# A change to a kernel

A Trainium2 kernel in raw Bass. Each change is traced through the code before it is run; then its result is given, and at the end why.

## The inputs

From the reference program:

~~~python
D_MODEL = 2048
BATCH = 1
SEQ = 256
DEPTH = 2
N_META = 16
CHUNK = 64
Q_BLOCK = 128
NORM_EPS = 1e-6
A_HEADS = 8
A_HEAD_DIM = 128
A_Q_RANK = 512
A_KV_RANK = 256
IDX_HEADS = 16
IDX_DIM = 64
TOPK_MAX = 256
TOPK_FRAC = 4
B_HEADS = 8
B_HEAD_DIM = 128
CONV_K = 4
C_HEADS = 8
C_QK_DIM = 256
C_V_DIM = 512
ROT_BASE = 10000.0
D_FF = -(-8 * D_MODEL // (3 * 256)) * 256
A_WIDTH = A_HEADS * A_HEAD_DIM
B_WIDTH = B_HEADS * B_HEAD_DIM
HY_IN_SIZES = (A_Q_RANK, A_KV_RANK, IDX_DIM, IDX_HEADS, 3 * B_WIDTH, B_WIDTH, B_HEADS, B_HEADS)
HY_IN_COLS = sum(HY_IN_SIZES)
C_QK_WIDTH = C_HEADS * C_QK_DIM
C_V_WIDTH = C_HEADS * C_V_DIM
RET_IN_SIZES = (C_QK_WIDTH, C_QK_WIDTH, C_V_WIDTH, C_V_WIDTH)
RET_IN_COLS = sum(RET_IN_SIZES)
N_EVEN = (DEPTH + 1) // 2
N_ODD = DEPTH // 2
kernel_name = 'hybrid_dsa_gdn_retention_trunk'
_drawn_inputs = setup_inputs
def setup_inputs(seed: int = 0) -> dict:
    key = jax.random.key(seed)
    keys = iter(jax.random.split(key, 32))
    f32 = jnp.float32
    def normal(shape, scale):
        return jax.random.normal(next(keys), shape, f32) * scale
    def gain(shape):
        return 1.0 + normal(shape, 0.02)
    ne, no = N_EVEN, N_ODD
    a_log = jnp.log(jax.random.uniform(next(keys), (ne, B_HEADS), f32, 1.0, 16.0))
    dt = jnp.exp(jax.random.uniform(next(keys), (ne, B_HEADS), f32,
                                    math.log(1e-3), math.log(1e-1)))
    return {
        'x': normal((BATCH, SEQ, D_MODEL), 1.0),
        'meta_tokens': normal((N_META, D_MODEL), 1.0),
        'mix_norm_pre': gain((DEPTH, D_MODEL)),
        'mix_norm_post': gain((DEPTH, D_MODEL)),
        'ffn_norm_pre': gain((DEPTH, D_MODEL)),
        'ffn_norm_post': gain((DEPTH, D_MODEL)),
        'hy_w_in': normal((ne, D_MODEL, HY_IN_COLS), D_MODEL ** -0.5),
        'dsa_q_norm': gain((ne, A_Q_RANK)),
        'dsa_w_uq': normal((ne, A_Q_RANK, A_WIDTH), A_Q_RANK ** -0.5),
        'dsa_w_qidx': normal((ne, A_Q_RANK, IDX_HEADS * IDX_DIM), A_Q_RANK ** -0.5),
        'dsa_kv_norm': gain((ne, A_KV_RANK)),
        'dsa_w_ukv': normal((ne, A_KV_RANK, 2 * A_WIDTH), A_KV_RANK ** -0.5),
        'dsa_kidx_norm': gain((ne, IDX_DIM)),
        'gdn_conv_w': normal((ne, CONV_K, 3 * B_WIDTH), CONV_K ** -0.5),
        'gdn_a_log': a_log,
        'gdn_dt_bias': dt + jnp.log(-jnp.expm1(-dt)),
        'gdn_o_norm': gain((ne, B_HEAD_DIM)),
        'hy_w_out': normal((ne, A_WIDTH + B_WIDTH, D_MODEL), (A_WIDTH + B_WIDTH) ** -0.5),
        'ret_w_in': normal((no, D_MODEL, RET_IN_COLS), D_MODEL ** -0.5),
        'ret_w_out': normal((no, C_V_WIDTH, D_MODEL), C_V_WIDTH ** -0.5),
        'ffn_w_gate': normal((DEPTH, D_MODEL, D_FF), D_MODEL ** -0.5),
        'ffn_w_up': normal((DEPTH, D_MODEL, D_FF), D_MODEL ** -0.5),
        'ffn_w_down': normal((DEPTH, D_FF, D_MODEL), D_FF ** -0.5),
    }
def setup_inputs(seed=0):
    import zlib
    import numpy as np
    out = dict(_drawn_inputs(seed))
    spreads = {}
    factors = {'ffn_norm_post': 2.968, 'dsa_kv_norm': 4.69, 'gdn_o_norm': 8.0}
    for name, (base, spread) in spreads.items():
        noise = np.random.default_rng([zlib.crc32(name.encode()), seed]).standard_normal(out[name].shape)
        drawn = base * np.exp(spread * noise) if base else spread * noise
        out[name] = jnp.asarray(drawn.astype(out[name].dtype))
    for name, factor in factors.items():
        out[name] = (out[name] * factor).astype(out[name].dtype)
    return out
~~~

## The kernel

This version passes the check below. Parts that the changes do not touch are left out, as marked.

~~~python
from contextlib import ExitStack
import numpy as np
import concourse.bass as bass
from concourse import mybir
F32 = mybir.dt.float32
F32R = mybir.dt.float32r
ACT = mybir.ActivationFunctionType
ALU = mybir.AluOpType
AX = mybir.AxisListType
P = 128
D = 2048
META = 16
SEQ = 256
T = META + SEQ
KC = D // P
DFF = 5632
HEADS = 8
EPS = 1e-6
BLK = [(0, 128), (128, 128), (256, 16)]
ROW = [(0, 128), (128, 256), (384, 272)]
ROWS_W = 656
TOPK = 64
IDX_HEADS = 16
IDX_DIM = 64
CH = 91
NCH = 3
LP = CH * NCH
LEVELS = 7
# ... lines 29 to 36 stand in the diff
TAKEN_EDGE = -3.3e38
def stage_table():
# ... lines 39 to 52 left out
THIRD = ("up0", "ret_in", "up2")
def thirds_upto(stage):
    order = list(stage_table())
    return sum(order.index(name) <= order.index(stage) for name in THIRD)
# ... lines 57 to 82 left out
    table, piece, sig, tile = {}, *dsa_at(HEADS - LAG)[:3]
# ... lines 84 to 96 left out
        piece, sig, tile = piece + 1, sig + 4, tile + 4
    return table, free
LAST_AT, SLOT_FREE = last_table()
class Steps:
    def __init__(self, sem, names):
        self.sem, self.names = sem, names.split()
    def after(self, name, rnd=0):
        return rnd * len(self.names) + (self.names.index(name) + 1)
def trunk(nc, a, out):
    ctx = ExitStack()
    st = stage_table()
    with ctx:
        def sb(name, shape, dt=F32, c=ctx):
            return c.enter_context(nc.sbuf_tensor(name, shape, dt))
        def sem(name):
            return ctx.enter_context(nc.semaphore(name))
# ... lines 113 to 118 left out
        raw = sb("raw", [P, 2, 16 * P])
        w_hi = sb("w_hi", [P, 2, 16 * P], F32R)
        w_lo = sb("w_lo", [P, 2, 16 * P], F32R)
        third_hi = sb("third_hi", [P, 16 * P], F32R)
        with ExitStack() as landing:
            third_raw = sb("third_raw", [P, 16 * P], F32, landing)
        third_lo = sb("third_lo", [P, 16 * P], F32R)
        gains = sb("gains", [P, 8, KC])
        ones = sb("ones", [P, P])
        ident = sb("ident", [P, P])
        sq = sb("sq", [P, 2, T])
        r_pre = sb("r_pre", [P, T])
# ... lines 131 to 138 left out
        with ExitStack() as first:
            y_hi = sb("y_hi", [P, KC, T], F32R, first)
# ... lines 141 to 145 left out
            kidx = sb("kidx", [P, T], F32, first)
            bias = sb("bias", [P, ROWS_W], F32, first)
# ... lines 148 to 170 left out
            top8 = sb("top8", [P, 8], F32, first)
            mx = sb("mx", [P, 3], F32, first)
# ... lines 173 to 180 stand in the diff
            mid_lo = sb("mid_lo", [P, 32 * SEQ], F32R, second)
            ffn_g = sb("ffn_g", [P, 2, T], F32, second)
            ffn_m = sb("ffn_m", [P, 2, T], F32, second)
            rope = sb("rope", [P, 2, T], F32, second)
# ... lines 185 to 190 stand in the diff
        def carve(cursor, shape):
            n = int(np.prod(shape[1:]))
            part = flat[0:shape[0], cursor[0]:cursor[0] + n]
            cursor[0] += n
            assert cursor[0] <= KC * T
            return part if len(shape) == 2 else part.rearrange("p (x y) -> p x y", x=shape[1])
        q_some = [gate[:, 0:2 * P], v_h[:, 1:3, :].rearrange("p c t -> p (c t)")]
# ... lines 198 to 208 left out
        kd = carve(c2, [CH, NCH, P])
        vb = carve(c2, [CH, NCH, P])
        wneg = carve(c2, [P, LP])
        c3 = list(c2)
        gb8 = carve(list(c2), [HEADS, 2, LP])
        qk_sq = carve(list(c2), [P, 2, T])
        q_h = carve(c3, [P, T])
# ... lines 216 to 226 stand in the diff
        BK_SUM, BK_D0, BK_D1, BK_0, BK_1, BK_2, BK_3 = 2, 2, 3, 4, 5, 6, 7
        h_in = [sem(f"h_in{i}") for i in range(4)]
# ... lines 229 to 232 left out
        const1_in = sem("const1_in")
        piece_in = [sem("piece_in0"), sem("piece_in1")]
        hi_ready = sem("hi_ready")
        lo_ready = sem("lo_ready")
        third_in = sem("third_in")
        third_hi_ready = sem("third_hi_ready")
        third_lo_ready = sem("third_lo_ready")
        products = sem("products")
        drained = sem("drained")
        scaled = sem("scaled")
# ... lines 243 to 250 left out
        rooted = sem("rooted")
# ... lines 252 to 257 left out
        LA = Steps(sem("lat_act"), "squared rooted hi_q hi_kv beta_exp exp ln a_exp decayed")
        LP_ = Steps(sem("lat_pe"), "summed index_w columns")
        LV = Steps(sem("lat_dve"), "pairs recip norm_q norm_kv lo shifted dt max abs one packed softplus nea decay "
# ... lines 261 to 263 left out
        scored = sem("scored")
        packed = sem("packed")
# ... lines 266 to 271 stand in the diff
        DV = Steps(sem("dsa_dve"), "scored maxed recips y_lo")
        DA = Steps(sem("dsa_act"), "vt exped probs values turned y_hi")
        GP = Steps(sem("gdn_pe"), "spread scores turned tm0 "
                   + " ".join(f"y{i} z{i} zt{i}" for i in range(1, LEVELS - 1))
                   + f" y{LEVELS - 1} zt{LEVELS - 1} w v0 k0 v1 k1 v2 o2")
        GA = Steps(sem("gdn_act"), "ln rnorm decayed decmat tm0 "
                   + " ".join(f"y{i}" for i in range(1, LEVELS)) + " w vn0 vn1 vn2")
        GV = Steps(sem("gdn_dve"), "select kq kb arg masked mats at0 tt0 rows "
# ... lines 280 to 284 left out
        GG = Steps(sem("gdn_pool"), " ".join(f"lev{i}" for i in range(1, WHOLE)))
        FP = Steps(sem("gate_pe"), "osum")
        FA = Steps(sem("gate_act"), "o ln rnorm y_hi")
# ... lines 288 to 294 stand in the diff
        block = ctx.enter_context(nc.Block())
# ... lines 296 to 304 left out
        FULL = 16 * P
        HALF_W = 8 * P
        def halves(width):
            if width <= HALF_W:
                return [(slice(0, width), 2)]
            return [(slice(0, HALF_W), 1), (slice(HALF_W, width), 1)]
        @block.sync
        def _(sp):
            sp.dma_start(gains[:], a["gains"]).then_inc(gains_in, 16)
            sp.dma_start(raw[:, 0], a["w_latent"][0]).then_inc(piece_in[0], 16)
            for i in range(4):
                sp.dma_start(h[:, 4 * i:4 * i + 4, :], a["x_t"][:, 4 * i:4 * i + 4, :]).then_inc(h_in[i], 16)
                if i == 0:
                    sp.dma_start(ones[:], a["ones"]).then_inc(ones_in, 16)
                if i == 1:
                    sp.dma_start(raw[:, 1], a["w_latent"][1]).then_inc(piece_in[1], 16)
            sp.dma_start(ident[:], a["ident"]).then_inc(const_in, 16)
            sp.dma_start(lat_gain[:, :], a["lat_gain"]).then_inc(const_in, 16)
            sp.dma_start(levels[:], a["levels"]).then_inc(const_in, 16)
            sp.dma_start(upto[:], a["upto"]).then_inc(const_in, 16)
            sp.dma_start(conv_w[:], a["conv_w"]).then_inc(const_in, 16)
            sp.dma_start(decay8[:, 0:2], a["decay8"]).then_inc(const_in, 16)
            sp.dma_start(fold[:], a["fold"]).then_inc(const_in, 16)
            def load(slot, width, src, piece):
                sp.wait_ge(lo_ready, 2 * (piece - 1))
# ... lines 330 to 344 stand in the diff
                    load(s, FULL, a["w_latent"][ds1(2 * i + s)], base + 2 * i + s)
            def load_head(i):
                for s in range(4):
                    load(s % 2, FULL, a["w_heads"][ds1(4 * i + s)], head_at(i)[0] + s)
            def load_dsa(i):
                for s in range(2):
                    load(s, 4 * P, a["w_dsa"][ds1(2 * i + s)], dsa_at(i)[0] + s)
# ... lines 352 to 410 left out
        def _(pe):
            def mm(o, lhs, rhs, start, stop):
                return nc.tensor.matmul(o, lhs, rhs, start=start, stop=stop)
# ... lines 414 to 497 left out
            def fresh_three(stage, norm, t0):
                base = st[stage][0]
                pe.wait_ge(lo_ready, 2 * base + 1)
                for k in range(KC + 2):
# ... lines 502 to 515 left out
                    if n >= 0:
                        if n == 0:
                            pe.wait_ge(third_lo_ready, 2 * THIRD.index(stage) + 2)
                        cut, o = slice(n * P, (n + 1) * P), ps[:, BK_2, t0:T]
# ... lines 520 to 568 left out
            def out_proj(stage, n_sub, n_chunks, width, src_hi, src_lo, t0, norm, ready):
                base, _, tile0 = st[stage]
                def tile(i, s, fresh):
                    for sub in range(n_sub):
                        slot = (n_sub * s + sub) % 2
# ... lines 574 to 607 left out
            def index_pair(i, slot):
                for c in INDEX_AT.get((i, slot), ()) if isinstance(i, int) else ():
# ... lines 610 to 614 left out
                    if c < FOLD0:
                        half = slice(IDX_DIM * (c % 2), IDX_DIM * (c % 2) + IDX_DIM)
                        if c < LAST2:
                            o, q, keys = ps[:, bank, 0:P], q_some[c // 4][half, c // 2 % 2 * P:c // 2 % 2 * P + P], P
                            pe.wait_ge(packed, 4 * (c // 2) + 4)
                        else:
                            o, q, keys = ps[:, bank, 0:T], q_last[half, :], T
# ... lines 622 to 642 left out
            def dsa_kv(i, bank=BK_D0):
# ... lines 644 to 647 left out
                multiply(ps[:, bank, 0:T], 1, 2, 2, lambda k: ckv_hi[:, k, 0:T], lambda k: ckv_lo[:, k, 0:T]
# ... lines 649 to 682 stand in the diff
                pe.wait_ge(DV.sem, DV.after("y_lo", i))
# ... lines 684 to 701 left out
                pe.wait_ge(GV.sem, GV.after("kb", i))
# ... lines 703 to 907 left out
            def columns():
                pe.wait_ge(LV.sem, LV.after("scan2"))
                for w in range(2):
                    for n in range(NCH):
                        c0 = (w * NCH + n) * HEADS
# ... lines 913 to 1026 left out
            def ret_tile(i, s, t0=0, behind=None):
                if isinstance(i, int) and s < 5:
                    pe.wait_ge(lo_ready, 2 * (base + s) + 1)
# ... lines 1030 to 1032 left out
                         behind=behind, piece=base + 12 * i + s).then_inc(products, 1)
            def turn_v(i, j):
# ... lines 1035 to 1042 stand in the diff
                    fresh_three("ret_in", norm, 0)
                    ret_tile(i, 3, 0, sum_behind(norm))
# ... lines 1045 to 1051 left out
                ret_tile(i, 7)
                turn_v(i, 2)
# ... lines 1054 to 1074 stand in the diff
                mm(ps[:, BK_2, 0:SEQ], ones[:], ret_sq[:, 0], True, True).then_inc(RP.sem, 1)
                ret_tile(i, 11, META)
# ... lines 1077 to 1079 left out
            def ready_ret(k):
                if k == 4 * (HEADS - 1):
                    pe.wait_ge(RV.sem, RV.after("y_lo", HEADS - 1))
# ... lines 1083 to 1086 left out
        def _(act):
            def split_hi(nth, width, piece, signals, step=1, parts=(0, 1)):
                if 0 in parts:
                    act.wait_ge(piece_in[piece % 2], 16 * nth)
                for b, (cut, count) in enumerate(halves(width)):
# ... lines 1092 to 1094 left out
                        act.wait_ge(products, signals + step * b)
                    nc.scalar.activation(w_hi[:, piece % 2, cut], raw[:, piece % 2, cut],
# ... lines 1097 to 1108 stand in the diff
                base, sig, _ = st[stage]
                if part is None:
                    act.wait_ge(piece_in[0], 16 * (base // 2 + 3 - thirds_upto(stage)))
                    act.wait_ge(products, sig + 4)
                    for cut, count in halves(FULL):
# ... lines 1114 to 1123 stand in the diff
            def square(norm, k, slot, src, src_ready, ready_at):
                t0 = FROM[norm]
                act.wait_ge(src_ready, ready_at)
                n = KC * norm + k
                if not (isinstance(n, int) and n < 2):
                    act.wait_ge(summed, n - 1)
                apart()
                nc.scalar.activation(sq[:, slot, t0:T], src[:, ds1(k), t0:T], ACT.Square).then_inc(squared, 1)
# ... lines 1132 to 1137 left out
            def take_root(norm, dst):
# ... lines 1139 to 1143 left out
                cut = slice(0, n) if norm % 2 else slice(t0, T)
# ... lines 1145 to 1211 left out
            def split_head(i, s, parts=(0, 1)):
                piece, sig, _, loads = head_at(i)
                w = 4 * P if s == 4 and not (isinstance(i, int) and i < LAG - 1) else FULL
                for p in parts:
                    if p >= len(halves(w)):
                        continue
                    cut, count = halves(w)[p]
# ... lines 1219 to 1245 left out
            for r, (bank, width) in enumerate(((BK_D1, 4 * P), (BK_0, 2 * P), (BK_1, P))):
                last = nc.scalar.activation(kq[:, 1 + r, 0:T], ps[:, bank, 0:T], ACT.Sqrt, scale=1.0 / width,
                                            bias=eps_col[:, 0:1])
# ... lines 1249 to 1277 left out
            def index_pair(i, slot):
                for c in INDEX_AT.get((i, slot), ()) if isinstance(i, int) else ():
# ... lines 1280 to 1285 left out
                    else:
                        keys = P if c < LAST2 else T if c < FOLD0 else 2 * P
# ... lines 1288 to 1304 left out
            def dsa_vt(i, bank=BK_D0):
                act.wait_ge(products, dsa_at(i)[1] + 3)
# ... lines 1307 to 1332 stand in the diff
                nc.scalar.activation(y_hi[:, ds1(i), :], ps[:, BK_D1, 0:T], ACT.Copy).then_inc(DA.sem, 1)
            def gdn_square(i):
                act.wait_ge(CA.sem, CA.after("silu1", i))
                to = kq[:, 2:4, 0:T] if isinstance(i, int) and i == 0 else qk_sq
                nc.scalar.activation(to, qkv[:, 0:2, 0:T], ACT.Square).then_inc(gdn_squared, 1)
# ... lines 1338 to 1609 left out
            def ret_y(i):
                act.wait_ge(RV.sem, RV.after("y", i))
                apart()
                nc.scalar.activation(mid_hi[:, bass.ds(i * 4 * SEQ, 4 * SEQ)],
                                     ret_sq[:].rearrange("p j t -> p (j t)"), ACT.Copy).then_inc(RA.sem, 1)
# ... lines 1615 to 1623 stand in the diff
                    nc.scalar.activation(ret_g[:, j], ret_g[:, j], ACT.Silu).then_inc(RA.sem, 1)
                for s in range(12):
                    if s > 4 or not (isinstance(i, int) and i == 0):
# ... lines 1627 to 1629 left out
                    if s == 0 and not (isinstance(i, int) and i == 0):
                        ret_y(i - 1)
                    if s == 3:
                        if not (isinstance(i, int) and i == 0):
                            act.wait_ge(RV.sem, RV.after("s2", i - 1))
                            apart()
# ... lines 1636 to 1641 stand in the diff
                        copy_v(3)
                        silu_g(0)
                    if s == 10:
                        silu_g(1)
                        act.wait_ge(RP.sem, RP.after("o", i))
                        nc.scalar.activation(ret_sq[:].rearrange("p j t -> p (j t)"),
                                             ps[:, BK_0:BK_1 + 1].rearrange("p b t -> p (b t)"), ACT.Square
                                             ).then_inc(RA.sem, 1)
                    if s == 11:
                        silu_g(2)
                        act.wait_ge(RP.sem, RP.after("osum", i))
                        nc.scalar.activation(ret_r[:], ps[:, BK_2, 0:SEQ], ACT.Sqrt, scale=1.0 / (4 * P),
                                             bias=eps_col[:, 0:1]).then_inc(RA.sem, 1)
# ... lines 1655 to 1661 left out
            ffn(1, 6)
# ... lines 1663 to 1674 stand in the diff
                V.tensor_tensor(third_lo[:, cut], third_raw[:, cut], third_hi[:, cut], ALU.subtract
                                ).then_inc(third_lo_ready, 1)
            def split_next(stage, i, q, per_round, width):
                split_lo((q + 1) % 2, width, st[stage][0] + per_round * i + q + 1)
            def take_r(norm, dst, meanwhile=None):
                t0 = FROM[norm]
                dve.wait_ge(rooted, norm + 1)
                cut = slice(0, len(token_blocks(norm))) if norm % 2 else slice(t0, T)
                V.reciprocal(dst[:, cut], dst[:, cut]).then_inc(r_ready, 1)
# ... lines 1684 to 1689 left out
            def fill_x(norm, piece=None):
# ... lines 1691 to 1699 left out
                else:
# ... lines 1701 to 1708 left out
                    for k in range(0, KC, 2):
# ... lines 1710 to 1715 left out
                        if k + 4 < KC:
# ... lines 1717 to 1723 stand in the diff
                t0 = FROM[norm]
                dve.wait_ge(x_hi_ready, KC * (norm // 2) + k + 1)
                V.scalar_tensor_tensor(x_lo[:, ds1(k), t0:T], h[:, ds1(k), t0:T], gains[:, norm, ds1(k)],
                                       x_hi[:, ds1(k), t0:T], ALU.mult, ALU.subtract).then_inc(x_lo_ready, 1)
# ... lines 1728 to 1775 left out
            def split_lo_part(i, s, parts):
                piece = head_at(i)[0]
                w = 4 * P if s == 4 and not (isinstance(i, int) and i < LAG - 1) else FULL
                for p in parts:
# ... lines 1780 to 1785 left out
                    cut = slice(p * w // 4, (p + 1) * w // 4)
# ... lines 1787 to 1822 left out
            dve.wait_ge(LA.sem, LA.after("rooted"))
# ... lines 1824 to 1887 left out
            def index_pair(i, slot):
                if not isinstance(i, int):
                    return
                for c in INDEX_AT.get((i, slot), ()):
# ... lines 1892 to 1894 left out
                    keys = P if c < LAST2 else 2 * P
# ... lines 1896 to 1914 left out
                if m == TOPK // 8 - 1:
# ... lines 1916 to 1920 left out
                    else:
                        V.tensor_scalar(acc, acc, TAKEN_EDGE, MASKED, ALU.is_gt, ALU.mult).then_inc(TV.sem, 1)
            def dsa_lo(i, s, width, start=0, end=2):
                split_lo(s % 2, width, dsa_at(i)[0] + s, start, end)
# ... lines 1925 to 1927 left out
            def dsa_take_k(i):
# ... lines 1929 to 1950 stand in the diff
                                ).then_inc(DV.sem, 1)
            def over(ap2, width):
                return ap2.to_broadcast([CH, NCH, width])
            def each(ap2):
                return ap2.unsqueeze(1).to_broadcast([CH, NCH, CH])
# ... lines 1956 to 2027 left out
                dve.wait_ge(FA.sem, FA.after("y_hi", i))
                V.tensor_tensor(y_lo[:, ds1(i + HEADS), :], o_m, y_hi[:, ds1(i + HEADS), :], ALU.subtract
                                ).then_inc(FV.sem, 1)
            def mixer_body(i, g, f, d):
# ... lines 2032 to 2107 left out
                index_pair(i, 14)
                index_pair(i, 15)
# ... lines 2110 to 2116 stand in the diff
                piece = LAST_AT[name][0] + second
                split_lo(piece % 2, width, piece, start, end)
# ... lines 2119 to 2256 left out
                dve.wait_ge(RA.sem, RA.after("g3", i))
# ... lines 2258 to 2266 left out
                dve.wait_ge(RA.sem, RA.after("y_hi", i))
                V.tensor_tensor(mid_lo[:, bass.ds(i * 4 * SEQ, 4 * SEQ)], ret_sq[:].rearrange("p j t -> p (j t)"),
                                mid_hi[:, bass.ds(i * 4 * SEQ, 4 * SEQ)], ALU.subtract).then_inc(RV.sem, 1)
            def ret_round(i):
                first = isinstance(i, int) and i == 0
                for s in range(12):
# ... lines 2273 to 2280 left out
                    if s == 11:
                        dve.wait_ge(RA.sem, RA.after("rooted", i))
                        V.reciprocal(ret_r[:], ret_r[:]).then_inc(RV.sem, 1)
# ... lines 2284 to 2286 left out
                    if s in (0, 2):
                        if s == 2:
                            dve.wait_ge(RG.sem, RG.after("q", i))
                        elif not first:
                            dve.wait_ge(RG.sem, RG.after("k", i - 1))
                        V.tensor_tensor(rot_a[:, 0, t0:T], tile, rope[:, 0, t0:T], ALU.mult)
                        V.tensor_tensor(rot_a[:, 1, t0:T], tile, rope[:, 1, t0:T], ALU.mult).then_inc(drained, 1)
                    elif s in (1, 3):
                        dst = q_rot if s == 1 else k_rot
                        V.tensor_tensor(dst[:, 0], tile, rope[:, 1, t0:T], ALU.mult)
                        V.tensor_tensor(dst[:, 1], tile, rope[:, 0, t0:T], ALU.mult).then_inc(drained, 1)
# ... lines 2298 to 2303 stand in the diff
                                        ).then_inc(drained, 1)
                    if s == 8:
                        dve.wait_ge(RP.sem, RP.after("scores", i))
# ... lines 2307 to 2314 stand in the diff
            ret_finish(HEADS - 1)
            out_proj("ret_out", 2, FULL, FULL, META, False, 5, begun=True, following="up2")
# ... lines 2317 to 2319 left out
            for k0, k1, k2 in ((0, 4, 8), (4, 8, 12), (8, 12, 14), (12, 14, 16)):
# ... lines 2321 to 2326 left out
        def _(pool):
            G = nc.gpsimd
# ... lines 2329 to 2352 left out
            def hide_later(b):
                q0, n = BLK[b]
# ... lines 2355 to 2358 left out
            def finish_bias(b):
                q0, n = BLK[b]
# ... lines 2361 to 2377 left out
            for l in range(1, WHOLE):
                if l == 2:
# ... lines 2380 to 2385 stand in the diff
            def square_sum(norm):
                t0 = FROM[norm]
                def add(k, slot):
                    pool.wait_ge(squared, KC * norm + k + 1)
                    if isinstance(k, int) and k == 0:
                        G.tensor_copy(sq_sum[:, t0:T], sq[:, slot, t0:T]).then_inc(summed, 1)
# ... lines 2392 to 2430 left out
                pool.wait_ge(RA.sem, RA.after("osq", i))
# ... lines 2432 to 2442 left out
def kernel(**inputs):
# ... lines 2444 to 2447 left out
    cut = np.cumsum([512, 256, IDX_DIM, IDX_HEADS, 3 * 1024, 1024, HEADS, HEADS])
# ... lines 2449 to 2490 left out
    row, head = np.arange(P)[:, None], np.arange(P)[:, None]
    arrays["fold"] = np.concatenate([(row % 16 == np.arange(16)) * (IDX_HEADS * IDX_DIM) ** -0.5,
                                     head // 2 == np.arange(8), head % 2 == np.arange(2),
                                     row % 64 == np.arange(64)], 1).astype(np.float32)
    inv = 1.0 / (np.float32(10000.0) ** np.linspace(0.0, 1.0, P, dtype=np.float32))
    ang = np.arange(T, dtype=np.float32)[None, :] * inv.astype(np.float32)[:, None]
# ... lines 2497 to 2506 stand in the diff
    aps = {k: nc.dram_tensor(f"in_{k}", v.shape, mybir.dt.from_np(v.dtype), kind="ExternalInput").ap()
           for k, v in arrays.items()}
    out = nc.dram_tensor("out_t", (P, KC, SEQ), F32, kind="ExternalOutput").ap()
# ... lines 2510 to 2513 left out
~~~

## The check

Each version is built for the chip and then run in the instruction-level simulator with its race detector on. The run must end, and the outputs must be finite and agree with the reference within bounds. A version can fail by a data race, a semaphore race, a deadlock, NaN or inf, wrong values, a read of memory that it has not written, or a refusal by the build. The simulator fills memory that was never written with NaN and refuses most reads of bytes that still belong to an earlier tile. The race detector takes semaphore waits and drains, with what follows from them, as order. Queue order serves between TensorE's matmuls and transposes, except in the row-tile case below; on another engine it does not order a compute instruction's write after an earlier compute instruction's read, whatever the distance. It also counts as data races, when nothing orders them, two engines on one PSUM bank and 32-partition quadrant, reads included; two matmuls from different row tiles of one tiling mode into one bank and quadrant; and two Pool instructions in which different Q7 cores both read or both write the same 16 partitions, the cores being counted from each operand's start partition. A wait on an engine's compute instruction covers its earlier compute instructions. Most reads of SBUF or PSUM bytes last written under another tensor's name are refused, padding included.

## Change 1, to the kernel above

~~~diff
--- before.py
+++ after.py
@@ -29,8 +29,12 @@
 WHOLE = 5
 HALF = DFF // P // 2
 SUB = HALF // 2
-TROW = [(0, 0, 272), (272, 128, 144), (416, 256, 16)]
-RROW = [(0, 0, 256), (256, 112, 144), (400, 240, 16)]
+QB = [(0, 91), (91, 91), (182, 90)]
+QROW = [(0, 91), (91, 182), (273, 272)]
+KROW = [(0, 0, 272), (272, 91, 181), (453, 182, 90)]
+RROW = [(0, 0, 256), (256, 112, 144)]
+R_TAIL = T - 32
+REL_W = 400 + 4 * 16
 MASKED = -1.0e30
 NONCAUSAL = -3.0e38
 TAKEN = -3.4e38
@@ -173,8 +177,8 @@
             rs = sb("rs", [P, 3], F32, first)
             rinv = sb("rinv", [P, 3], F32, first)
             v_h = sb("v_h", [P, 3, P], F32, first)
-            dsa_s = sb("dsa_s", [P, ROWS_W], F32, first)
-            p_t = sb("p_t", [P, 432], F32, first)
+            dsa_s = sb("dsa_s", [P, 546], F32, first)
+            p_t = sb("p_t", [P, 543], F32, first)
             gsel = dsa_s[0:HEADS, 0:2 * LP].rearrange("p (w t) -> p w t", w=2)
         with ExitStack() as second:
             mid_hi = sb("mid_hi", [P, 32 * SEQ], F32R, second)
@@ -185,6 +189,7 @@
             lg = sb("lg", [P, HEADS], F32, second)
             q_rot = sb("q_rot", [P, 2, SEQ], F32, second)
             k_rot = sb("k_rot", [P, 2, T], F32, second)
+            k_tail = sb("k_tail", [P, 2, P], F32, second)
             rot_a = sb("rot_a", [P, 2, T], F32, second)
             ret_sq = sb("ret_sq", [P, 4, SEQ], F32, second)
             ret_r = sb("ret_r", [P, SEQ], F32, second)
@@ -216,11 +221,14 @@
         k_h = carve(c3, [P, T])
         o_sq = carve(c3, [P, T])
         o_m = carve(c3, [P, T])
+        bias_q = [bias[0:91, 0:91], carve(c3, [91, 182]), kidx[0:90, :]]
         c4 = [0]
-        rel = carve(c4, [P, 416])
-        dmask = carve(c4, [P, 416])
-        ret_s = carve(c4, [P, 416])
-        v_rows = carve(c4, [P, 3, 512])
+        rel = carve(c4, [P, REL_W])
+        dmask = carve(c4, [P, REL_W])
+        ret_s = carve(c4, [P, REL_W])
+        v_rows = carve(c4, [P, 2, 512])
+        v_tail = carve(c4, [P, 4, 32])
+        v_tail_rows = carve(c4, [P, P])
         v_t = carve(c4, [P, T])
         ret_g = carve(c4, [P, 4, SEQ])
         ps = ctx.enter_context(nc.psum_tensor("ps", [P, 8, 512], F32))
@@ -266,6 +274,8 @@
         TV = Steps(sem("top_dve"), " ".join(f"m{i} r{i}" for i in range(TOPK // 8)) + " chosen")
         causal = sem("causal")
         bias_done = sem("bias_done")
+        bias_clear = sem("bias_clear")
+        bias_moved = sem("bias_moved")
         CV = Steps(sem("conv_dve"), "t00 t01 t02 t03 t10 t11 t12 t13 t20 t21 t22 t23")
         CA = Steps(sem("conv_act"), "silu0 silu1 silu2 gate")
         DP = Steps(sem("dsa_pe"), "logits vturned turned attended")
@@ -288,7 +298,7 @@
         FV = Steps(sem("gate_dve"), "om0 om1 y_lo")
         RP = Steps(sem("ret_pe"), "vt0 vt1 vt2 vt3 scores o osum")
         RV = Steps(sem("ret_dve"), "s s2 recip gr y y_lo")
-        RA = Steps(sem("ret_act"), "dmask vr0 vr1 vr2 vr3 g0 g1 osq g2 rooted g3 y_hi")
+        RA = Steps(sem("ret_act"), "dmask vr0 vr1 k_tail vr2 vr3 g0 g1 osq g2 rooted g3 y_hi")
         RG = Steps(sem("ret_pool"), "q k pair sum")
         rope_ready = sem("rope_ready")
         cleared = sem("cleared")
@@ -330,15 +340,16 @@
                 sp.dma_start(raw[:, slot, 0:width], src).then_inc(piece_in[slot], 16)
             def load_third(stage, src):
                 if stage != THIRD[0]:
-                    sp.wait_ge(products, st[THIRD[THIRD.index(stage) - 1]][1] + 6)
+                    sp.wait_ge(products, st[THIRD[THIRD.index(stage) - 1]][1] + 7)
                 sp.dma_start(third_raw[:], src).then_inc(third_in, 16)
             def load_opening(stage, src):
                 base = st[stage][0]
                 for s in range(2):
                     load(s, FULL, src(s), base + s)
                 load(0, FULL, src(4), base + 2)
-                load(1, FULL, src(3), base + 3)
-                load(1, FULL, src(5), base + 5)
+                sp.wait_ge(third_lo_ready, 2 * THIRD.index(stage) + 2)
+                sp.dma_start(third_raw[:], src(3)).then_inc(third_in, 16)
+                load(1, FULL, src(5), base + 3)
             base = st["latent"][0]
             with sp.Fori(1, 4) as i:
                 for s in range(2):
@@ -649,34 +660,36 @@
                          ).then_inc(products, 1)
             def dsa_vturn(i):
                 pe.wait_ge(DA.sem, DA.after("probs", i))
-                for b, (q0, n) in enumerate(BLK):
-                    last = nc.tensor.transpose(ps[0:n, BK_D1, b * P:(b + 1) * P], p_t[:, q0:q0 + n], ident[:])
-                last.then_inc(DP.sem, 1)
+                for b, (q0, n) in enumerate(QB):
+                    nc.tensor.transpose(ps[0:n, BK_D1, b * P:(b + 1) * P], p_t[:, q0:q0 + n], ident[:])
+                c0 = QROW[2][0] + q0
+                nc.tensor.transpose(ps[0:n, BK_D1, 3 * P:3 * P + n], dsa_s[0:n, c0:c0 + n], ident[0:n, 0:n]
+                                    ).then_inc(DP.sem, 1)
             def dsa_logits(i, g=None):
                 if g is not None:
                     pe.wait_ge(GA.sem, GA.after("ln", g))
                 pe.wait_ge(drained, dsa_at(i)[2] + 2)
                 pe.wait_ge(DA.sem, DA.after("vt", i))
-                for b, (q0, n) in enumerate(BLK):
-                    keys = ROW[b][1]
-                    o = ps[0:n, BK_D0, 128 * b:128 * b + keys] if b < 2 else ps[0:n, BK_D1, 0:keys]
+                for b, (q0, n) in enumerate(QB):
+                    c0, keys = QROW[b]
+                    o = ps[0:n, BK_D0, c0:c0 + keys] if b < 2 else ps[0:n, BK_D1, 0:keys]
                     last = mm(o, q_h[:, q0:q0 + n], k_h[:, 0:keys], True, True)
                 last.then_inc(DP.sem, 1)
             def dsa_turn(i):
                 dsa_vturn(i)
-                for kb, (c0, qf, nq) in enumerate(TROW):
-                    k0, nk = BLK[kb]
-                    for b, (q0, n) in enumerate(BLK):
+                for kb, (c0, qf, nq) in enumerate(KROW[:2]):
+                    k0, nk = QB[kb]
+                    for b, (q0, n) in enumerate(QB):
                         if b >= kb:
                             c = c0 + q0 - qf
                             last = nc.tensor.transpose(ps[0:nk, BK_D0, c:c + n],
-                                                       dsa_s[0:n, ROW[b][0] + k0:ROW[b][0] + k0 + nk],
+                                                       dsa_s[0:n, QROW[b][0] + k0:QROW[b][0] + k0 + nk],
                                                        ident[0:n, 0:n])
                 last.then_inc(DP.sem, 1)
             def dsa_attend(i):
                 pe.wait_ge(DA.sem, DA.after("turned", i))
-                for kb, (c0, qf, nq) in enumerate(TROW):
-                    nk = BLK[kb][1]
+                for kb, (c0, qf, nq) in enumerate(KROW):
+                    nk = QB[kb][1]
                     last = mm(ps[:, BK_D1, qf:qf + nq], v_h[0:nk, kb, :], p_t[0:nk, c0:c0 + nq], kb == 0, kb == 2)
                 last.then_inc(DP.sem, 1)
             def dsa_end(i):
@@ -1035,8 +1048,11 @@
                 pe.wait_ge(drained, tile0 + 12 * i + 4 + j + 1)
                 if j:
                     pe.wait_ge(RA.sem, RA.after(f"vr{j - 1}", i))
-                for b, (q0, n) in enumerate(BLK):
+                for b, (q0, n) in enumerate(BLK[:2]):
                     last = nc.tensor.transpose(ps[0:n, BK_D1, b * P:(b + 1) * P], v_t[:, q0:q0 + n], ident[:])
+                if j == 3:
+                    last = nc.tensor.transpose(ps[:, BK_D1, 2 * P:3 * P], v_tail.rearrange("p j t -> p (j t)"),
+                                               ident[:])
                 last.then_inc(RP.sem, 1)
             def ret_round(i, norm=None):
                 if norm is not None:
@@ -1054,21 +1070,26 @@
                 ret_tile(i, 8, META)
                 turn_v(i, 3)
                 pe.wait_ge(RG.sem, RG.after("k", i))
+                pe.wait_ge(RA.sem, RA.after("k_tail", i))
                 for kb, (c0, q0, nq) in enumerate(RROW):
                     k0, nk = BLK[kb]
                     for c in range(2):
-                        last = mm(ps[0:nk, BK_D0, c0:c0 + nq], k_rot[:, c, k0:k0 + nk], q_rot[:, c, q0:q0 + nq],
-                                  c == 0, c == 1)
+                        mm(ps[0:nk, BK_D0, c0:c0 + nq], k_rot[:, c, k0:k0 + nk], q_rot[:, c, q0:q0 + nq],
+                           c == 0, c == 1)
+                for c in range(2):
+                    last = mm(ps[:, BK_D0, 400:416], k_tail[:, c], q_rot[:, c, SEQ - 16:SEQ], c == 0, c == 1)
                 last.then_inc(RP.sem, 1)
                 ret_tile(i, 9, META)
                 pe.wait_ge(RV.sem, RV.after("s2", i))
                 pe.wait_ge(RA.sem, RA.after("vr3", i))
-                for j in range(4):
-                    for kb, (c0, q0, nq) in enumerate(RROW):
-                        nk = BLK[kb][1]
-                        c = SEQ * (j % 2) + q0
-                        last = mm(ps[:, BK_0 + j // 2, c:c + nq], v_rows[0:nk, kb, j * P:(j + 1) * P],
-                                  ret_s[0:nk, c0:c0 + nq], kb == 0, kb == 2)
+                for b in range(2):
+                    o = ps[:, BK_0 + b, :].rearrange("p (j t) -> p j t", j=2)
+                    for j in range(2):
+                        for kb, (c0, q0, nq) in enumerate(RROW):
+                            mm(o[:, j, q0:q0 + nq], v_rows[:, kb, (2 * b + j) * P:(2 * b + j + 1) * P],
+                               ret_s[:, c0:c0 + nq], j == 0 and kb == 0, False)
+                    tail = ret_s[:, 400 + 32 * b:432 + 32 * b].rearrange("p (j t) -> p j t", j=2)
+                    last = mm(o[:, :, SEQ - 16:SEQ], v_tail_rows, tail, False, True)
                 last.then_inc(RP.sem, 1)
                 ret_tile(i, 10, META)
                 pe.wait_ge(RG.sem, RG.after("sum", i))
@@ -1097,12 +1118,12 @@
                                          ACT.Copy).then_inc(hi_ready, count)
             def split_next(stage, i, q, per_round, width, parts=(0, 1)):
                 base, sig, _ = st[stage]
-                missing = thirds_upto(stage) if q % 2 and q > 0 else 0
+                missing = thirds_upto(stage) - (stage in THIRD and isinstance(i, int) and i == 0 and q <= 0)
                 split_hi(base // 2 + per_round // 2 * i + (q + 1) // 2 + 1 - missing, width, q + 1,
                          sig + 2 * per_round * i + 2 * q - 1, parts=parts)
             def split_third(stage, b):
                 if b == 0:
-                    act.wait_ge(third_in, 16 * (THIRD.index(stage) + 1))
+                    act.wait_ge(third_in, 16 * (2 * THIRD.index(stage) + 1))
                 cut = slice(b * HALF_W, (b + 1) * HALF_W)
                 nc.scalar.activation(third_hi[:, cut], third_raw[:, cut], ACT.Copy).then_inc(third_hi_ready, 1)
             def split_opening(stage, part):
@@ -1114,10 +1135,10 @@
                         nc.scalar.activation(w_hi[:, 0, cut], raw[:, 0, cut], ACT.Copy).then_inc(hi_ready, count)
                     return
                 if part == 0:
-                    act.wait_ge(piece_in[1], 16 * (base // 2 + 2))
+                    act.wait_ge(third_in, 16 * (2 * THIRD.index(stage) + 2))
                 act.wait_ge(products, sig + (1, 4)[part])
                 cut, count = halves(FULL)[part]
-                nc.scalar.activation(w_hi[:, 1, cut], raw[:, 1, cut], ACT.Copy
+                nc.scalar.activation(w_hi[:, 1, cut], third_raw[:, cut], ACT.Copy
                                      ).then_inc(hi_ready, count + (2 if part == 0 else 0))
             def apart():
                 act.wait_ge(cleared, 1)
@@ -1307,26 +1328,27 @@
                 nc.scalar.activation(p_t[:, 0:T], ps[:, bank, 0:T], ACT.Copy).then_inc(DA.sem, 1)
             def dsa_values(i):
                 act.wait_ge(DP.sem, DP.after("vturned", i))
-                nc.scalar.activation(v_h[:, 0:2].rearrange("p b t -> p (b t)"), ps[:, BK_D1, 0:2 * P], ACT.Copy)
-                nc.scalar.activation(v_h[0:16, 2], ps[0:16, BK_D1, 2 * P:3 * P], ACT.Copy).then_inc(DA.sem, 1)
+                nc.scalar.activation(v_h[0:91, 0:2].rearrange("p b t -> p (b t)"), ps[0:91, BK_D1, 0:2 * P], ACT.Copy)
+                nc.scalar.activation(v_h[0:90, 2], ps[0:90, BK_D1, 2 * P:3 * P], ACT.Copy).then_inc(DA.sem, 1)
             def dsa_exp(i):
                 act.wait_ge(DV.sem, DV.after("maxed", i))
-                for b, (q0, n) in enumerate(BLK):
-                    c0, keys = ROW[b]
+                for b, (q0, n) in enumerate(QB):
+                    c0, keys = QROW[b]
                     last = nc.scalar.activation(dsa_s[0:n, c0:c0 + keys], dsa_s[0:n, c0:c0 + keys], ACT.Exp,
                                                 bias=mx[0:n, b:b + 1], accum_out=rs[0:n, b:b + 1])
                 last.then_inc(DA.sem, 1)
             def dsa_probs(i):
                 act.wait_ge(DV.sem, DV.after("recips", i))
-                for b, (q0, n) in enumerate(BLK):
-                    c0, keys = ROW[b]
+                for b, (q0, n) in enumerate(QB):
+                    c0, keys = QROW[b]
                     last = nc.scalar.activation(dsa_s[0:n, c0:c0 + keys], dsa_s[0:n, c0:c0 + keys], ACT.Copy,
                                                 scale=rinv[0:n, b:b + 1])
                 last.then_inc(DA.sem, 1)
             def dsa_turned(i):
                 act.wait_ge(DP.sem, DP.after("turned", i))
-                nc.scalar.activation(p_t[:, 0:416], ps[:, BK_D0, 0:416], ACT.Copy)
-                nc.scalar.activation(p_t[0:16, 416:432], ps[0:16, BK_D0, 416:432], ACT.Copy).then_inc(DA.sem, 1)
+                nc.scalar.activation(p_t[0:91, 0:453], ps[0:91, BK_D0, 0:453], ACT.Copy)
+                nc.scalar.activation(p_t[0:90, 453:543], ps[0:90, BK_D1, 3 * P:3 * P + 90], ACT.Copy
+                                     ).then_inc(DA.sem, 1)
             def dsa_y(i):
                 act.wait_ge(DP.sem, DP.after("attended", i))
                 apart()
@@ -1615,9 +1637,10 @@
             def ret_round(i, last):
                 def copy_v(j):
                     act.wait_ge(RP.sem, RP.after(f"vt{j}", i))
+                    if j == 3:
+                        nc.scalar.activation(v_tail_rows, ps[:, BK_D1, 2 * P:3 * P], ACT.Copy)
                     nc.scalar.activation(v_rows[:, 0:2, j * P:(j + 1) * P],
-                                         ps[:, BK_D1, 0:2 * P].rearrange("p (b t) -> p b t", b=2), ACT.Copy)
-                    nc.scalar.activation(v_rows[0:16, 2, j * P:(j + 1) * P], ps[0:16, BK_D1, 2 * P:3 * P], ACT.Copy
+                                         ps[:, BK_D1, 0:2 * P].rearrange("p (b t) -> p b t", b=2), ACT.Copy
                                          ).then_inc(RA.sem, 1)
                 def silu_g(j):
                     act.wait_ge(drained, tile0 + 12 * i + 8 + j + 1)
@@ -1636,6 +1659,11 @@
                         nc.scalar.activation(dmask, rel, ACT.Exp, scale=lg[:, ds1(i)]).then_inc(RA.sem, 1)
                     if s in (6, 7):
                         copy_v(s - 6)
+                    if s == 7:
+                        act.wait_ge(RG.sem, RG.after("k", i))
+                        nc.scalar.activation(k_tail[:].rearrange("p c (j t) -> p c j t", j=4),
+                                             k_rot[:, :, R_TAIL:T].unsqueeze(2).to_broadcast([P, 2, 4, 32]), ACT.Copy
+                                             ).then_inc(RA.sem, 1)
                     if s == 8:
                         copy_v(2)
                     if s == 9:
@@ -1663,12 +1691,12 @@
         @block.vector
         def _(dve):
             V = nc.vector
-            def split_lo(slot, width, piece, start=0, end=2, skipped=0):
+            def split_lo(slot, width, piece, start=0, end=2):
                 for b, (cut, count) in enumerate(halves(width)):
                     if start <= b < end:
                         dve.wait_ge(hi_ready, 2 * piece + b + 1)
                         V.tensor_tensor(w_lo[:, slot, cut], raw[:, slot, cut], w_hi[:, slot, cut],
-                                        ALU.subtract).then_inc(lo_ready, count + (2 * skipped if b == 0 else 0))
+                                        ALU.subtract).then_inc(lo_ready, count)
             def split_third(stage, b):
                 dve.wait_ge(third_hi_ready, 2 * THIRD.index(stage) + b + 1)
                 cut = slice(b * HALF_W, (b + 1) * HALF_W)
@@ -1717,7 +1745,10 @@
                             scale_pair(norm - 1, k + 4)
                         if k == 6:
                             split_lo(1, FULL, piece, 1)
-                    split_lo(1, FULL, piece + 2, skipped=1)
+                    for b, (cut, count) in enumerate(halves(FULL)):
+                        dve.wait_ge(hi_ready, 2 * (piece + 2) + b + 1)
+                        V.tensor_tensor(w_lo[:, 1, cut], third_raw[:, cut], w_hi[:, 1, cut], ALU.subtract
+                                        ).then_inc(lo_ready, count + (2 if b == 0 else 0))
                     split_lo(0, FULL, piece + 3, 0, 1)
                 take_r(norm, r_pre)
             def x_low(norm, k):
@@ -1929,22 +1960,23 @@
                 dve.wait_ge(products, dsa_at(i)[1] + 2)
                 V.tensor_copy(k_h, ps[:, 1, 0:T]).then_inc(drained, 1)
             def dsa_score(i):
+                dve.wait_ge(bias_moved, 4 * 16)
                 dve.wait_ge(DP.sem, DP.after("logits", i))
-                for b, (q0, n) in enumerate(BLK):
-                    c0, keys = ROW[b]
-                    src = ps[0:n, BK_D0, 128 * b:128 * b + keys] if b < 2 else ps[0:n, BK_D1, 0:keys]
-                    last = V.scalar_tensor_tensor(dsa_s[0:n, c0:c0 + keys], src, P ** -0.5, bias[0:n, c0:c0 + keys],
+                for b, (q0, n) in enumerate(QB):
+                    c0, keys = QROW[b]
+                    src = ps[0:n, BK_D0, c0:c0 + keys] if b < 2 else ps[0:n, BK_D1, 0:keys]
+                    last = V.scalar_tensor_tensor(dsa_s[0:n, c0:c0 + keys], src, P ** -0.5, bias_q[b],
                                                   ALU.mult, ALU.add)
                 last.then_inc(DV.sem, 1)
                 dve.wait_ge(DV.sem, DV.after("scored", i))
-                for b, (q0, n) in enumerate(BLK):
-                    c0, keys = ROW[b]
+                for b, (q0, n) in enumerate(QB):
+                    c0, keys = QROW[b]
                     last = V.tensor_reduce(mx[0:n, b:b + 1], dsa_s[0:n, c0:c0 + keys], AX.X, ALU.max, negate=True)
                 last.then_inc(DV.sem, 1)
             def dsa_recip(i):
                 dve.wait_ge(DA.sem, DA.after("exped", i))
-                V.reciprocal(rinv[:, 0:2], rs[:, 0:2])
-                V.reciprocal(rinv[0:16, 2:3], rs[0:16, 2:3]).then_inc(DV.sem, 1)
+                V.reciprocal(rinv[0:91, 0:2], rs[0:91, 0:2])
+                V.reciprocal(rinv[0:90, 2:3], rs[0:90, 2:3]).then_inc(DV.sem, 1)
             def dsa_y(i):
                 dve.wait_ge(DA.sem, DA.after("y_hi", i))
                 V.tensor_tensor(y_lo[:, ds1(i), :], ps[:, BK_D1, 0:T], y_hi[:, ds1(i), :], ALU.subtract
@@ -2110,7 +2142,6 @@
                 take_tile(i, 3)
             mixer_body(1, 0, None, None)
             mixer_body(2, 1, 0, None)
-            dve.wait_ge(bias_done, 3)
             with dve.Fori(0, HEADS - LAG) as i:
                 mixer_body(i + 3, i + 2, i + 1, i)
             def last_lo(name, width, start=0, end=2, second=0):
@@ -2298,6 +2329,7 @@
                     elif s < 8:
                         if s > 4:
                             dve.wait_ge(RP.sem, RP.after(f"vt{s - 5}", i))
+                        V.tensor_tensor(v_tail[:, s - 4], tile[:, R_TAIL:T], r_pre[:, R_TAIL:T], ALU.mult)
                         V.tensor_tensor(v_t, tile, r_pre[:], ALU.mult).then_inc(drained, 1)
                     else:
                         V.tensor_tensor(ret_g[:, s - 8], ps[:, s % 2, META:T], r_pre[:, META:T], ALU.mult
@@ -2307,8 +2339,11 @@
                         dve.wait_ge(RA.sem, RA.after("dmask", i))
                         V.scalar_tensor_tensor(ret_s[:, 0:400], ps[:, BK_D0, 0:400], (2 * P) ** -0.5, dmask[:, 0:400],
                                                ALU.mult, ALU.mult).then_inc(RV.sem, 1)
-                        V.scalar_tensor_tensor(ret_s[0:16, 400:416], ps[0:16, BK_D0, 400:416], (2 * P) ** -0.5,
-                                               dmask[0:16, 400:416], ALU.mult, ALU.mult).then_inc(RV.sem, 1)
+                        V.scalar_tensor_tensor(ret_s[:, 400:REL_W].rearrange("p (j t) -> p j t", j=4),
+                                               ps[:, BK_D0, 400:416].unsqueeze(1).to_broadcast([P, 4, 16]),
+                                               (2 * P) ** -0.5,
+                                               dmask[:, 400:REL_W].rearrange("p (j t) -> p j t", j=4),
+                                               ALU.mult, ALU.mult).then_inc(RV.sem, 1)
             ret_round(0)
             with dve.Fori(1, HEADS) as i:
                 ret_round(i)
@@ -2380,6 +2415,15 @@
                     hide_later(1)
                 level(1, l)
             finish_bias(1)
+            G.memset(bias_q[1][:, P:182], MASKED).then_inc(bias_clear, 1)
+            G.memset(bias_q[2][:, 2 * P:T], MASKED).then_inc(bias_clear, 1)
+            pool.wait_ge(bias_done, 3)
+            pool.wait_ge(bias_clear, 2)
+            for to, part in ((bias_q[1][0:37, 0:P], bias[91:P, 0:P]),
+                             (bias_q[1][37:91, :], bias[0:54, P:P + 182]),
+                             (bias_q[2][0:74, 0:2 * P], bias[54:P, P:3 * P]),
+                             (bias_q[2][74:90, :], bias[0:16, 3 * P:ROWS_W])):
+                pool.dma_start(to, part).then_inc(bias_moved, 16)
             with pool.Fori(2, HEADS) as i:
                 for l in range(1, WHOLE):
                     level(i, l)
@@ -2497,10 +2541,13 @@
     arrays["rope"] = np.stack([np.cos(ang), np.sin(ang)], 1).astype(np.float32)
     log_gamma = np.log(1.0 - 2.0 ** (-5.0 - np.arange(HEADS)))
     arrays["log_gamma"] = np.tile(log_gamma.astype(np.float32), (P, 1))
-    rel = np.full((P, 416), 1.0e9, np.float32)
+    rel = np.full((P, REL_W), 1.0e9, np.float32)
     for (c0, q0, nq), (k0, nk) in zip(RROW, BLK):
         dist = (META + q0 + np.arange(nq))[None, :] - (k0 + np.arange(nk))[:, None]
         rel[:nk, c0:c0 + nq] = np.where(dist >= 0, dist, 1.0e9)
+    dist = np.arange(16)[None, :] - np.arange(16)[:, None]
+    for j in range(4):
+        rel[32 * j + 16:32 * j + 32, 400 + 16 * j:416 + 16 * j] = np.where(dist >= 0, dist, 1.0e9)
     arrays["rel"] = rel
     arrays = {k: np.ascontiguousarray(v) for k, v in arrays.items()}
     nc = bacc.Bacc("TRN2", target_bir_lowering=False, num_devices=1, dynamic_dma_scratch_size=1024)
~~~

### Trace

1. Diff, in order.
- Constants: QB, QROW, KROW replace TROW; RROW loses its third row; R_TAIL = 240; REL_W = 464.
- dsa_s is 546 wide and p_t 543; k_tail is new in `second`.
- carve: bias_q, rel/dmask/ret_s at 464, v_rows with two blocks, v_tail, v_tail_rows.
- Semaphores bias_clear and bias_moved; RA gains k_tail.
- SP: load_third waits +7; load_opening puts src(3) into third_raw on third_in, and src(5) into raw slot 1 as base + 3.
- PE: dsa_vturn, logits, turn, attend; turn_v; retention scores and values.
- ACT: piece_in and third_in counts, split_opening from third_raw, DSA copies, v_tail_rows, k_tail.
- DVE: split_lo without `skipped`, piece 3 lo from third_raw, dsa_score with bias_q, recip, the bias_done wait removed, v_tail, ret_s tail.
- Pool: two memsets and four DMAs build bias_q. Host: rel.

2. DSA shapes. Logits put blocks 0 and 1 at BK_D0 0:91 and 91:273, and block 2 at BK_D1 0:272. dsa_s ends at 273 + 272 = 545, within 546, which gsel (2 x 273) also needs. dsa_turn, kb = 0, writes columns 0:272; kb = 1 writes 272 + q0 - 91, ending at 453; both fit one bank. The third key block is turned in dsa_vturn from dsa_s columns 455:545 into BK_D1 384:474, and ACT copies it to p_t[0:90, 453:543]. ACT reads it after "turned", which follows on the PE. Attend rewrites BK_D1 only after DA "turned". Every contraction is 91 or 90 rows, so the old 16-row operands are gone. This closes.

3. The bias. bias_q[1] rows 0:37 are queries 91 to 127 from `bias[91:P, 0:P]`; rows 37:91 are queries 128 to 181 from columns 128:310. bias_q[2] rows 0:74 are queries 182 to 255, and rows 74:90 are the last 16. Key columns that no DMA fills are memset to MASKED, with bias_clear 2 awaited before the DMAs that overlap them. DVE waits `bias_moved, 4 * 16`, which only all four DMAs can meet; the Trainium skill says only the full count of 16 per DMA means landed. The removed bias_done wait is covered, because Pool waits bias_done 3 before the DMAs. Whether PE has finished with kidx at the second memset rests on finish_bias, whose lines are left out.

4. Piece counts. In a third stage, pieces 2 and 3 do not pass through raw, so each slot lacks one load. For piece 5 (q = 4), nth = base//2 + 2 + 1 - thirds_upto; slot 1 has had base//2 - (thirds_upto - 1) loads before the stage, plus pieces 1 and 5, which is the same number. For q = 0 at i = 0 the current third is rightly not subtracted. third_in counts two per stage: 2*idx + 1, then 2*idx + 2. hi_ready after part 0 is 2base + 4 + 3 = 2(base + 3) + 1, which is what DVE waits for; lo_ready again gains 3 and then 1. `load(1, FULL, src(5), base + 3)` waits lo_ready 2base + 4, when piece 1 is out of raw slot 1. The counts close.

5. Where third_raw lies. The kernel has `with ExitStack() as landing:` around `third_raw = sb("third_raw", [P, 16 * P], F32, landing)`, and the block ends before `third_lo = sb("third_lo", [P, 16 * P], F32R)`. third_raw is released and the next tensor, of the same 8192 bytes a partition, takes its place. The same scheme puts `second` over `first`. So third_lo sits on third_raw, and DVE's `third_lo[:, cut] = third_raw[:, cut] - third_hi[:, cut]` works in place. This agrees with the old wait in load_third: a new load was held until the previous stage's products reached sig + 6, the end of the three fused tiles, although ACT and DVE were done with the raw data far sooner.

6. Does the new src(3) load respect that overlay? SP runs `sp.wait_ge(third_lo_ready, 2 * THIRD.index(stage) + 2)` and then `sp.dma_start(third_raw[:], src(3))`. For "up0" the wait is for 2, met when DVE has written both halves of third_lo. That is the very event PE waits for before its first use: at n == 0, `pe.wait_ge(third_lo_ready, 2 * THIRD.index(stage) + 2)`. After it PE takes `cut = slice(n * P, (n + 1) * P)` for n = 0 to 15. So the value 2 starts both PE's reads of third_lo and a DMA that writes all 16 cuts of the same bytes.

7. Is there some other order? Before that DMA, SP's `load(0, FULL, src(4), base + 2)` waits lo_ready 2(base + 1), which is DVE's work on piece 0. Nothing printed there waits on products of this stage. The other side does not wait either before its first cuts: there PE needs no third_in of src(3); that is consumed by ACT's split_opening part 0 for the later tile. ACT's `products, sig + 1` comes after the landing and guards w_hi[1], not third_lo. So the DMA write and PE's reads of the first cuts, from n = 0, are unordered.

8. Can timing hide it? The race detector counts waits, not times. The PE loop over KC + 2 steps is also paced by x, which DVE still fills in pairs with piece splits between, while a DMA pays about 2 µs of fixed cost by the Trainium skill's DMA page. Either PE has read early cuts when the write arrives, or PE meets bytes last written as third_raw. The first is a plain write after an unordered read; the second is the same race the other way, and would also be refused as another tensor's bytes. Correct values would need all reads to finish first.

9. The `+7` in load_third. By split_next, sig + 7 is the first half of piece 3 and sig + 8 the second. DVE's b = 1 read of third_raw is therefore not covered by that count alone. Whether a later lo_ready wait on SP comes before the next load_third is in left-out lines; this stays only a possibility.

10. Retention. Keys 256 to 271 sit in rows 32j + 16 to 32j + 31; rel elsewhere is 1e9 and the decay there goes to zero. v_tail_rows row 32j + t holds token 240 + t of v tile j, so one 128-row matmul serves both j of a bank. `start` is set only for j = 0, kb = 0; j = 1 finds its bits clear and overwrites, as the Trainium skill's PSUM page allows for disjoint columns of one bank. k_tail is written by ACT after RG "k", and PE waits on it. The carve total is 3 x 464 + 1024 + 128 + 128 + 272 + 1024 = 3968, under 4352. This closes.

11. Weighing. Step 6 is met at the first third stage, "up0", on every schedule: a DMA into third_raw and PE's first reads of third_lo share bytes with no order between them. Step 9 is later and only possible. A refused stale read is the nearest alternative report for the same fault. The forecast is a data race.

Verdict before the run: it fails with a data race (chance of passing: 5 in 100).

### Result

The version failed with a data race.

~~~text
RaceCondition: Single-core race (core 0)
READ(third_lo) without proper synchronization with prior op WRITE(third_raw) that updates third_in to 32, but this READ only waited on third_in >= 16. The prior op is SDMA packets on HWDGE queue of SP (qSPDynamicHW) engines 0,1,2,3,4,5,6,7,8,9,10,11,12,13,14,15 (#95 on engine 0).
Prior Instruction I-269 :  SP DMACopy wait:S[third_lo_ready]>=2 out=[dt.float32@third_raw_set:[[2048, 128], [1, 2048]]] in=[dt.float32@in_w_up_set+786432:[[2048, 128], [1, 2048]]] queue=qSPDynamicHW mode=Copy oob_is_err=True cce_op=AluOpType.bypass single_packet=False ant_dge_precooked=True  update:S[third_in]+=16
Current Instruction I-3832 :  PE Matmult out=[dt.float32@ps_set+3072:[[4096, 128], [1, 272]]] in=[dt.float32r@x_hi_set:[[4352, 128], [1, 272]], dt.float32r@third_lo_set:[[2048, 128], [1, 128]]] start_tensor_calc=False stop_tensor_calc=False tile_size=(128, 128) tile_position=(0, 0) 
~~~

## Trying a fix

Step 6 found this: I-269 is SP's src(3) DMA, waiting only third_lo_ready 2 and raising third_in to 32; I-3832 is PE's third_lo matmul, ordered after 16. SP needs sig + 6; split_opening part 0 must not hold ACT before that. Step 9 needs sig + 8.

~~~diff
--- before.py
+++ after.py
@@ -341,5 +341,5 @@
             def load_third(stage, src):
                 if stage != THIRD[0]:
-                    sp.wait_ge(products, st[THIRD[THIRD.index(stage) - 1]][1] + 7)
+                    sp.wait_ge(products, st[THIRD[THIRD.index(stage) - 1]][1] + 8)
                 sp.dma_start(third_raw[:], src).then_inc(third_in, 16)
             def load_opening(stage, src):
@@ -349,4 +349,5 @@
                 load(0, FULL, src(4), base + 2)
                 sp.wait_ge(third_lo_ready, 2 * THIRD.index(stage) + 2)
+                sp.wait_ge(products, st[stage][1] + 6)
                 sp.dma_start(third_raw[:], src(3)).then_inc(third_in, 16)
                 load(1, FULL, src(5), base + 3)
@@ -1136,9 +1137,10 @@
                     return
                 if part == 0:
-                    act.wait_ge(third_in, 16 * (2 * THIRD.index(stage) + 2))
-                act.wait_ge(products, sig + (1, 4)[part])
-                cut, count = halves(FULL)[part]
-                nc.scalar.activation(w_hi[:, 1, cut], third_raw[:, cut], ACT.Copy
-                                     ).then_inc(hi_ready, count + (2 if part == 0 else 0))
+                    return
+                act.wait_ge(third_in, 16 * (2 * THIRD.index(stage) + 2))
+                act.wait_ge(products, sig + 4)
+                for b, (cut, count) in enumerate(halves(FULL)):
+                    nc.scalar.activation(w_hi[:, 1, cut], third_raw[:, cut], ACT.Copy
+                                         ).then_inc(hi_ready, count + (2 if b == 0 else 0))
             def apart():
                 act.wait_ge(cleared, 1)
~~~

At sig + 6 the three fused tiles have ended, so the DMA follows every third_lo read. Part 1 already waits for sig + 4, likely after the last x_hi write, so both halves there avoid a cycle if part 0 stood earlier. hi_ready still gains 3, then 1. The left-out calls between the parts, and faults hidden behind the first, are the main risks. Chance of passing: 66 in 100.

The patched version passed the check.

The run confirms the patch as a whole, not its hunks singly, and it was not run on a chip. The `+ 6` wait cures the fault. It gives up the landing of `src(3)` during the fused tiles, and `src(5)`, issued next, waits too. That `+ 6` ends them, the need for `+ 8` and a hold by part 0 rest on left-out lines, so both extra edits stay guesses. Taking `third_raw` out of the `landing` scope would also part the two buffers, if SBUF has the room; that was not run.

## Why change 1 failed

The deciding rule is that a DMA's write into shared bytes must be ordered, by waits or drains and what follows from them, after a compute engine's last read of what lies there. It comes from the code's overlay and the message. Before the change this load went into `raw`, and the next `third_raw` load waited for the earlier third stage's count + 6.

On a chip, the race could multiply by raw weights (not run).

The trace in hindsight. Steps 5 to 7 decided it.

Step 2 is false in "Every contraction is 91 or 90 rows": the logits contract `q_h` and `k_h` over 128 partitions. The finding does not rest on it.

Step 8's two directions are narrowed: the message reports the write as prior and the read as unordered after it.

Step 9's doubt about +7 is not settled by the runs: the patched version waits for +8, and no run tested that line alone.

Step 3's `kidx` doubt, step 5's "three fused tiles" and step 8's pacing by x rested on left-out lines. The patched version keeps the `kidx` code and passes.

To carry over. When a load is moved into a buffer allocated in a scope that closes before the next tensor, find what lies over those bytes and make the load wait for that tensor's last reader, not for the event that lets its readers start.
